# A change to a kernel

A Trainium2 kernel in Tile for eight cores. Each change is traced through the code before it is run; then its result is given, and at the end why.

## The inputs

From the reference program:

~~~python
D_MODEL = 2048
BATCH = 1
SEQ = 256
DEPTH = 2
GRID_W = 64
CTX_LEN = 256
N_MIXERS = 2
MIXER_MLA = 0
MIXER_FOURIER = 1
N_MLA_LAYERS = (DEPTH + 1) // 2
N_FNO_LAYERS = DEPTH // 2
N_HEADS = 16
Q_LORA = 512
KV_LORA = 512
QK_NOPE = 128
QK_ROPE = 64
V_DIM = 128
ROPE_BASE = 10000.0
Q_BLOCK = 128
SM_SCALE = (QK_NOPE + QK_ROPE) ** -0.5
FNO_GROUPS = 8
FNO_GROUP_DIM = D_MODEL // FNO_GROUPS
D_FF = 5632
CONV_W = 3
NORM_EPS = 1e-6
N_MOD = 6
kernel_name = "hybrid_mla_fnet_convffn_dit"
_drawn_inputs = setup_float32
def setup_float32(seed: int = 0) -> dict:
    key = jax.random.key(0)
    ks = jax.random.split(key, 20)
    nrm = jax.random.normal
    f32 = jnp.float32
    D = D_MODEL
    return {
        "x": nrm(ks[0], (BATCH, SEQ, D), f32),
        "c": nrm(ks[1], (BATCH, D), f32),
        "ctx": nrm(ks[2], (BATCH, CTX_LEN, D), f32),
        "c_ctx": nrm(ks[3], (D,), f32),
        "ada_w": nrm(ks[4], (DEPTH, D, N_MOD * D), f32) * D ** -0.5,
        "ada_b": nrm(ks[5], (DEPTH, N_MOD * D), f32) * 0.02,
        "norm1_g": 1.0 + 0.02 * nrm(ks[6], (DEPTH, D), f32),
        "norm2_g": 1.0 + 0.02 * nrm(ks[7], (DEPTH, D), f32),
        "mla_w_dqkv": nrm(ks[8], (N_MLA_LAYERS, D, Q_LORA + KV_LORA + QK_ROPE), f32) * D ** -0.5,
        "mla_q_norm_g": 1.0 + 0.02 * nrm(ks[9], (N_MLA_LAYERS, Q_LORA), f32),
        "mla_kv_norm_g": 1.0 + 0.02 * nrm(ks[10], (N_MLA_LAYERS, KV_LORA), f32),
        "mla_w_uq": nrm(ks[11], (N_MLA_LAYERS, Q_LORA, N_HEADS * (QK_NOPE + QK_ROPE)), f32) * Q_LORA ** -0.5,
        "mla_w_ukv": nrm(ks[12], (N_MLA_LAYERS, KV_LORA, N_HEADS * (QK_NOPE + V_DIM)), f32) * KV_LORA ** -0.5,
        "mla_w_o": nrm(ks[13], (N_MLA_LAYERS, N_HEADS * V_DIM, D), f32) * (N_HEADS * V_DIM) ** -0.5,
        "fno_w": nrm(ks[14], (N_FNO_LAYERS, D, D), f32) * D ** -0.5,
        "ffn_w_up": nrm(ks[15], (DEPTH, D, 2 * D_FF), f32) * D ** -0.5,
        "ffn_conv_w": nrm(ks[16], (DEPTH, CONV_W, 2 * D_FF), f32) * CONV_W ** -0.5,
        "ffn_conv_b": nrm(ks[17], (DEPTH, 2 * D_FF), f32) * 0.02,
        "ffn_w_down": nrm(ks[18], (DEPTH, D_FF, D), f32) * D_FF ** -0.5,
        "final_norm_g": 1.0 + 0.02 * nrm(ks[19], (D,), f32),
    }
def setup_float32(seed=0):
    import zlib
    import numpy as np
    out = dict(_drawn_inputs(seed))
    spreads = {}
    factors = {'norm1_g': 6.941,
     'norm2_g': 2.841,
     'mla_q_norm_g': 8.0,
     'mla_kv_norm_g': 8.0,
     'ffn_conv_b': 3.589,
     'final_norm_g': 2.922}
    for name, (base, spread) in spreads.items():
        noise = np.random.default_rng([zlib.crc32(name.encode()), seed]).standard_normal(out[name].shape)
        drawn = base * np.exp(spread * noise) if base else spread * noise
        out[name] = __import__('jax').numpy.asarray(drawn.astype(out[name].dtype))
    for name, factor in factors.items():
        out[name] = (out[name] * factor).astype(out[name].dtype)
    return out
def setup_inputs():
    return {k: jnp.asarray(v).astype(jnp.bfloat16) for k, v in setup_float32(0).items()}
~~~

## The kernel

This version passes the check below. Parts that the changes do not touch are left out, as marked.

~~~python
import numpy as np
import ml_dtypes
import concourse.bass as bass
import concourse.tile as tile
from concourse import mybir
BF = mybir.dt.bfloat16
F32 = mybir.dt.float32
F16 = mybir.dt.float16
ALU = mybir.AluOpType
ACTF = mybir.ActivationFunctionType
AX = mybir.AxisListType
DEP = mybir.DependencyInfo(mybir.DependencyClass.Sync, mybir.DependencyReason.DATA)
G8 = [list(range(8))]
A8 = ("core_a", "core_b", "hbm")
D = 2048
EPS = 1e-6
DFF = 5632
FF = DFF // 8
SM = 192 ** -0.5
CAP = 1100000
def input_shard_spec():
    return {
# ... lines 23 to 34 left out
def _tables():
# ... lines 36 to 54 left out
    C, S = np.cos(th) / 16.0, np.sin(th) / 16.0
# ... lines 56 to 60 left out
class _K:
    def __init__(self, tc, ins, outs):
        self.tc, self.nc, self.ins, self.outs = tc, tc.nc, ins, outs
        self.loads = []
        self.q = []
        self.pending = None
        self.ncoll = 0
    def load(self, out, in_):
        self.q.append((out, in_))
    def mark(self, name):
        self.q.append(name)
    def gate(self, ins, name):
        self.pending = ins
        self.pump(name)
    def pump(self, name):
        while True:
            e = self.q.pop(0)
            if isinstance(e, str):
                assert e == name, (e, name)
                return
            i = self.issue(*e)
            if self.pending is not None:
                self.tc.add_manual_dep(i.ins, self.pending.ins.name, DEP, reason="gate")
                self.pending = None
    def issue(self, out, in_):
# ... lines 86 to 89 left out
        tot = n
        for prev, m in reversed(self.loads):
            tot += m
            if tot > CAP:
                self.tc.add_manual_dep(i.ins, prev.ins.name, DEP, reason="window")
# ... lines 95 to 97 left out
    def coll(self, outs, sems):
        self.ncoll += 1
        return self.tc.collective(replica_groups=G8, shared_outs=outs, sems=sems)
    def run(self):
        tc, nc, ins = self.tc, self.nc, self.ins
        early_np, trig_np, late_np, sel_np = _tables()
        early_d = nc.inline_tensor(early_np, name="early_tab")
        trig_d = nc.inline_tensor(trig_np, name="trig_tab")
        late_d = nc.inline_tensor(late_np, name="late_tab")
        self.sel_d = nc.inline_tensor(sel_np, name="sel_tab")
        import contextlib
        with contextlib.ExitStack() as st:
            P = lambda name, bufs=1: st.enter_context(tc.sbuf_pool(name=name, bufs=bufs))
            self.cp = P("const")
            self.wp = P("weights")
            self.tp = P("work", 2)
            self.psp = st.enter_context(tc.psum_pool(name="ps", bufs=6))
            self.psm = st.enter_context(tc.psum_pool(name="psm", bufs=1))
            ET = mybir.EngineType
            with tc.manual_schedule(engines={ET.PE, ET.Activation, ET.DVE, ET.Pool, ET.SP}):
                self.body(early_d, trig_d, late_d)
    def mm(self, shape=(128, 512), dt=F32):
        return self.psp.tile(list(shape), dt, name="mm", tag="mm")
    def sm(self, shape, dt=F32):
        return self.psm.tile(list(shape), dt, name="smt", tag="smt", bufs=2)
    def warm(self, n):
        ps = self.sm([128, 256])
        for _ in range(int(2 * n)):
            self.nc.tensor.matmul(ps[:], self.fill[:, 0:128], self.fill[:], start=True, stop=True)
    def body(self, early_d, trig_d, late_d):
        tc, nc, ins = self.tc, self.nc, self.ins
        cp, wp, tp = self.cp, self.wp, self.tp
        V, A, T, PL = nc.vector, nc.scalar, nc.tensor, nc.gpsimd
        T_ = lambda shape, dt, name, tag=None: cp.tile(list(shape), dt, name=name, tag=tag or name)
# ... lines 132 to 140 left out
        PL.dma_start(out=rc_[0:16, :], in_=ins["c"].rearrange("o (k p) -> (o k) p", p=128))
        PL.dma_start(out=rc_[16:32, :], in_=ins["c_ctx"].rearrange("(k p) -> k p", p=128))
        A.dma_start(out=early[:], in_=early_d[:, :])
        rows = T_([28, 128], BF, "rows")
        rowsB = T_([14, 128], BF, "rowsB")
        PL.dma_start(out=rows[0:4, :], in_=ins["norm1_g"].rearrange("l (t p) -> (l t) p", p=128))
# ... lines 147 to 155 left out
        pls = [wp.tile([128, 8, 192 + 64 * i], F16, name=f"pl{i}", tag=f"dnw{i}", bufs=1) for i in range(2)]
        rc1 = [wp.tile([128, 8, 192 + 64 * i], F16, name=f"rc1{i}", tag="dnw2" if i else "late", bufs=1) for i in range(2)]
        G = {}
        ada = {}
        def load_ada(l, m, halves=None, brk=None, at=2):
            if halves:
                hs_ = [wp.tile([128, 8, 256], BF, name="adah", tag=t, bufs=1) for t in halves]
                sl = lambda k: (hs_[k // 8], k % 8)
            else:
                w = wp.tile([128, 16, 256], BF, name="adaw", tag="adaw", bufs=3)
                sl = lambda k: (w, k)
            src = ins["ada_w"][l, :, m * 2048 : (m + 1) * 2048][:, bass.ds(pid * 256, 256)]
            src = src.rearrange("(k p) n -> p k n", p=128)
            for q in range(4):
                t, o = sl(q * 4)
                if q == at and brk:
                    self.mark(brk)
                self.load(t[:, o : o + 4, :], src[:, q * 4 : q * 4 + 4, :])
            ada[l, m] = lambda k, c: sl(k)[0][:, sl(k)[1], c * 128 : (c + 1) * 128]
        load_ada(0, 1)
        wdq = wp.tile([128, 2, 1152], BF, name="wdq", tag="wdq", bufs=1)
# ... lines 177 to 180 left out
        wuq = wp.tile([128, 4, 512], BF, name="wuq")
        usrc = ins["mla_w_uq"].rearrange("o (t p) n -> p (o t) n", p=128)
        self.load(wuq[:, :, 0:384], usrc)
        wukv = wp.tile([128, 4, 512], BF, name="wukv", tag="wukv", bufs=1)
# ... lines 185 to 194 left out
        def load_col(w, src):
            for q in range(4):
                self.load(w[:, q * 4 : q * 4 + 4, :], src[:, q * 4 : q * 4 + 4, :])
        load_ada(0, 2)
        wo = wp.tile([128, 16, 256], BF, name="wo", tag="wo", bufs=1)
        wsrc = ins["mla_w_o"].rearrange("o (t p) n -> p (o t) n", p=128)
        load_ada(0, 4, brk='c')
# ... lines 202 to 204 left out
        dnt = wp.tile([128, 2048], BF, name="dnt")
        def load_up(l, g, marks={}):
            c0, n, vo = ((0, 256, 256), (256, 448, 512))[g]
            w = wp.tile([128, 16, vo + n], BF, name=f"up{g}", tag=f"up{g}", bufs=1)
            wv = w[:].rearrange("p (r t) n -> p t r n", t=2)
            m = (4, 2)[g]
            i = 0
            for t in range(2):
                for r0 in range(0, 8, m):
                    for h in range(2):
                        if i in marks:
                            self.mark(marks[i])
                        i += 1
                        src = ins["ffn_w_up"][l][:, h * DFF : (h + 1) * DFF][:, bass.ds(pid * FF + c0, n)]
                        src = src.rearrange("(r t p) n -> p t r n", t=2, p=128)[:, t, r0 : r0 + m, :]
                        self.load(wv[:, t, r0 : r0 + m, h * vo : h * vo + n], src)
            up[l, g] = w
        def load_dn(l):
            src = ins["ffn_w_down"][l]
            ws = []
            for jj in range(3):
                w = wp.tile([128, 2 if jj < 2 else 1, 2048], BF, name="dnw", tag=f"dnw{jj}", bufs=1)
                for q in range(2 if jj < 2 else 1):
                    j = jj * 2 + q
                    for c in range(2):
                        cs_ = slice(c * 1024, (c + 1) * 1024)
                        self.load(w[:, q, cs_], src[j * 128 : (j + 1) * 128, cs_])
                    ws.append(w[:, q, :])
            self.load(dnt[0:64, :], src[640:704, :])
            ws.append(dnt[:])
            dn[l] = ws
        ones = T_([128, 128], BF, "ones")
        V.memset(ones[:], 1.0)
        mhalf = T_([128, 4], F32, "mhalf")
# ... lines 239 to 266 left out
        n1g = lambda l: vec[:, 2 * l : 2 + 2 * l]
# ... lines 268 to 272 left out
        mods = {}
        gps = {}
        def gemv_mm(l, m, both=False):
            w = ada[l, m]
            n = 2 if both else 1
            ps = self.sm([128, 2, 2])
            for t in range(2):
                for k in range(16):
                    T.matmul(ps[:, t, 0:n], w(k, t), cs[:, k, 0:n],
                             start=k == 0, stop=k == 15)
            gps[l, m] = ps
        def gemv_add(l, m, both=False, out=None):
            ps = gps[l, m]
            o = out if out is not None else T_([128, 2, 2], F32, f"mod{l}{m}")
            b = adabv[:, l, m, :]
            if both:
                V.tensor_tensor(o[:], ps[:], b.unsqueeze(2).broadcast_to([128, 2, 2]), ALU.add)
            else:
                V.tensor_tensor(o[:, :, 0], ps[:, :, 0], b, ALU.add)
            mods[l, m] = o
            return o
        def gemv(l, m, both=False, out=None):
            gemv_mm(l, m, both)
            return gemv_add(l, m, both, out)
        def gvec(l, m, g, name, both=False, k=float(D) ** 0.5):
            o = mods[l, m]
            r = T_([128, 2, 2], F32, name)
            gs = T_([128, 2], F32, name + "s")
            V.tensor_scalar(gs[:], g, k, None, ALU.mult)
            for t in range(2):
                n = 2 if both else 1
                V.tensor_scalar(r[:, t, 0:n], o[:, t, 0:n], 1.0, gs[:, t : t + 1], ALU.add, ALU.mult)
            return r
# ... lines 306 to 324 left out
        gemv_add(0, 1, both=True)
# ... lines 326 to 332 left out
        with self.coll([r[:] for r in rc1] + [bpr[:]], 3) as cc:
            def wkv(t, c0):
                return wdq[:, t, c0 : c0 + 128]
            def dq(i, k):
                ev = A.copy if i else V.tensor_copy
                pl = pls[i]
                if k == 0:
                    ps = self.mm([128, 2, 256])
                    for j2 in range(2):
                        j = 2 * i + j2
                        for t in range(2):
                            T.matmul(ps[:, j2, :], wdq[:, t, j * 128 : (j + 1) * 128], hs[:, t, 256:512],
                                     start=t == 0, stop=t == 1)
                    ev(pl[:, :, 0:192].rearrange("p r (j f) -> p r j f", j=2)[:, :, :, 0:32],
                       ps[:].rearrange("p j (r i) -> p r j i", r=8))
                else:
                    ps = self.mm()
                    c0 = 512 + (2 * i + k - 1) * 128
                    for t in range(2):
                        T.matmul(ps[:], wkv(t, c0), hs[:, t, :], start=t == 0, stop=t == 1)
                    dst = pl[:, :, (k - 1) * 96 + 32 : k * 96] if k < 3 else pl[:, :, 192:256]
                    return ev(dst.rearrange("p r (g i) -> p r g i", g=2), v_kv(ps[:]))
            sstot = T_([128, 4], F32, "sstot")
# ... lines 356 to 358 left out
            V.tensor_scalar(r1l[:], sstot[:], 1.0 / D, EPS, ALU.mult, ALU.add)
            PL.tensor_copy(wdq[:, :, 1088:1152], wdq[:, :, 1024:1088])
            PL.tensor_tensor(r1t[:], r1l[:], mhalf[:], ALU.pow)
            incs = []
            for k in range(4):
                for i in ((1, 0) if k < 3 else (1,)):
                    last = dq(i, k)
                if k == 1:
# ... lines 367 to 378 left out
            def send1(i):
                incs.append(cc.remote_dma_broadcast_einops(rc1[i][:], pls[i][:], remote_sem=cc.sems[i],
                                                           rearrange="R p S f -> S p R f"))
            send1(0)
            xT = T_([128, 2, 256], BF, "xT")
            V.tensor_copy(xT[:], xps_[0][:])
            gemv_mm(0, 0, both=True)
            self.warm(5)
            shr = T_([128, 2, 2], F16, "shr")
            for v in range(2):
                V.tensor_tensor(shr[:, :, 1 - v], gps[0, 0][:, :, v], adabv[:, 0, 0, :], ALU.add)
            psB = self.sm([128, 14])
            for j in range(4):
                for t in range(2):
                    T.matmul(psB[:, 3 * j : 3 * j + 1], wdq[:, t, j * 128 : (j + 1) * 128], shr[:, t, 1:2],
                             start=t == 0, stop=t == 1)
            for j in range(5):
                c0 = 512 + j * 128
                o = 3 * j + 1 if j < 4 else 12
                for t in range(2):
                    T.matmul(psB[:, o : o + 2], wkv(t, c0), shr[:, t, :], start=t == 0, stop=t == 1)
            self.warm(1.5)
            bp = T_([128, 14], F16, "bp")
            last = V.tensor_copy(bp[:], psB[:])
            self.gate(last, 'c')
            incb = cc.remote_dma_broadcast_einops(bpr[:], bp[:], remote_sem=cc.sems[2], repeat="R p f -> S p R f")
            send1(1)
# ... lines 406 to 415 left out
            V.tensor_copy(epsr[:], psE[:])
            qrz = {}
            for h in range(2):
                qrz[h] = T_([128, 256], F16, f"qrz{h}")
                PL.memset(qrz[h][:], 0.0)
            PL.memset(act[64:128, 5, :], 0.0)
            PL.tensor_copy(wuq[:, :, 384:512].rearrange("p j (h f) -> p j h f", h=2),
                           wuq[:, :, 0:384].rearrange("p j (h f) -> p j h f", h=2)[:, :, :, 128:192])
            cc.wait_inc(cc.sems[0], inc0, acquire=[rc1[0][:]])
            cc.wait_inc(cc.sems[2], incb, acquire=[bpr[:]])
            cc.wait_inc(cc.sems[1], inc, acquire=[rc1[1][:]])
        load_ada(0, 3)
        load_up(0, 0, {4: 'd'})
        self.mark('e')
        load_up(0, 1)
        load_dn(0)
        load_ada(0, 5)
        load_ada(1, 1)
        load_ada(1, 0)
        late = wp.tile([128, 2048], BF, name="late", tag="late", bufs=1)
        self.load(late[:, 0:1024], late_d[:, :])
        fno = wp.tile([128, 16, 256], BF, name="fno", tag="wo", bufs=1)
        load_col(fno, ins["fno_w"].rearrange("o (t p) n -> p (o t) n", p=128))
        load_ada(1, 2, halves=("wdq", "wukv"))
        load_ada(1, 4, halves=("wuq", "adax"), brk='f', at=1)
        self.mark('g')
        load_ada(1, 3)
        self.mark('h')
        load_up(1, 0, {4: 'i'})
        load_up(1, 1)
        load_dn(1)
        load_ada(1, 5)
        self.mark('j')
        rc2 = T_([128, 8, 448], F16, "rc2", "B0")
        with self.coll([rc2[:]], 1) as cc:
            vps = self.sm([128, 14], BF)
            T.transpose(vps[:], rowsB[:, :], ident[0:14, 0:14])
            V.tensor_copy(vecB[:], vps[:])
            for g in range(3):
                base = 4 if g == 0 else 8
                V.tensor_copy(gg[:, :, g], vecB[:, base : base + 4])
            csq = T_([128, 384], BF, "csq")
# ... lines 458 to 481 left out
            V.tensor_scalar(r2l[:], psC[:], 1.0 / 512, epsr[:], ALU.mult, ALU.add)
            PL.tensor_tensor(r2[:], r2l[:], mhalf[0:96, 0:1], ALU.pow)
            psK = self.sm([128, 32])
            T.matmul(psK[:], rotT, krx[:], start=True, stop=True)
# ... lines 486 to 498 left out
            last = V.tensor_tensor(m2[:, 0:384].rearrange("p (j f) -> p j f", j=4),
                            cg[:].rearrange("p (j g) i -> p j (g i)", g=3),
                            psR[:].unsqueeze(1).broadcast_to([128, 4, 96]), ALU.mult)
            self.gate(last, 'd')
            inc = cc.remote_dma_broadcast_einops(rc2[:], m2[:], remote_sem=cc.sems[0], repeat="R p f -> S p R f")
            PL.memset(dnt[64:128, :], 0.0)
            cvr = T_([8, 1408], BF, "cvr", "S0")
            for (nm, r0, n) in (("ffn_conv_w", 0, 6), ("ffn_conv_b", 6, 2)):
                src = ins[nm]
                src = src.rearrange("l k (h f) -> (l k) h f", h=2) if n == 6 else src.rearrange("l (h f) -> l h f", h=2)
                PL.dma_start(out=cvr[r0 : r0 + n, 0:1280].rearrange("a (h f) -> a h f", h=2),
                             in_=src[:, :, bass.ds(gpid * FF, 640)])
                PL.dma_start(out=cvr[r0 : r0 + n, 1280:1408].rearrange("a (h f) -> a h f", h=2),
                             in_=src[:, :, bass.ds(gpid * FF + 640, 64)])
            cc.wait_inc(cc.sems[0], inc, acquire=[rc2[:]])
        def conv_vecs():
            cvv = T_([128, 11, 8], F32, "cvv")
            cvp = self.sm([128, 11, 8], BF)
            for ct in range(11):
                o = 1280 if ct == 10 else (ct % 2) * 640 + (ct // 2) * 128
                T.transpose(cvp[:, ct, :], cvr[:, o : o + 128], ident[0:8, 0:8])
            V.tensor_copy(cvv[:], cvp[:])
            self.cw = lambda l, k, ct: cvv[:, ct, l * 3 + k : l * 3 + k + 1]
            self.cb = lambda l, ct: cvv[:, ct, 6 + l : 7 + l]
            for l in range(2):
                csum[l] = T_([128, 11], F32, f"csum{l}")
                V.tensor_reduce(csum[l][:], cvv[:, :, l * 3 : l * 3 + 3], AX.X, ALU.add)
        csum = {}
        self.warm(9)
        ckvc = T_([128, 4, 8, 64], F16, "ckvc", "S1")
        for j in range(4):
            PL.tensor_copy(ckvc[:, j, :, :], rc2[:, :, j * 96 + 32 : j * 96 + 96])
        cq = lambda j: rc2[:, :, j * 96 : j * 96 + 32]
        ckv = lambda j: rc2[:, :, j * 96 + 32 : j * 96 + 96]
        qn, kn = {}, {}
        qr_ps = self.mm([128, 256])
        for j in range(4):
            T.matmul(qr_ps[:], wuq[:, j, 384:512], cq(j), start=j == 0, stop=j == 3)
        qr = T_([128, 256], F16, "qr")
        A.copy(qr[:], qr_ps[:])
        def qproj(h):
            ps = self.mm([128, 256])
            for j in range(4):
                T.matmul(ps[:], wuq[:, j, h * 192 : h * 192 + 128], cq(j), start=j == 0, stop=j == 3)
            qn[h] = T_([128, 256], F16, f"qn{h}")
            V.tensor_copy(qn[h][:], ps[:])
        def kproj(h):
            ps = self.mm()
            for j in range(4):
                T.matmul(ps[:], wukv[:, j, h * 256 : h * 256 + 128], ckv(j), start=j == 0, stop=j == 3)
            kn[h] = T_([128, 512], F16, f"kn{h}")
            A.copy(kn[h][:], ps[:])
        qproj(0)
        kproj(0)
        rot_ps = self.sm([128, 256])
        T.matmul(rot_ps[:], rotT, qr[:], start=True, stop=True)
        t1 = tp.tile([128, 256], F32, name="t1", bufs=1)
        t2 = tp.tile([128, 256], F32, name="t2", bufs=1)
        V.tensor_tensor(t1[:], qr[:], cosT, ALU.mult)
        V.tensor_tensor(t2[:], rot_ps[:], sinT, ALU.mult)
        for h in range(2):
            V.tensor_tensor(qrz[h][h * 64 : h * 64 + 64, :], t1[h * 64 : h * 64 + 64, :],
                            t2[h * 64 : h * 64 + 64, :], ALU.add)
        qproj(1)
        kproj(1)
        vt = T_([128, 4, 256], BF, "vt", "xtok")
        vr = lambda j: wukv[:, j, :].rearrange("p (h f) -> p h f", h=2)[:, :, 128:256]
        oall = [T_([128, 8, 256], BF, f"oall{h}", f"A{h}") for h in range(2)]
        om = [T_([128, 256], BF, f"om{h}") for h in range(2)]
        blocks = [(h, qt) for h in range(2) for qt in range(2)]
        pTs = [T_([128, 4, 256], BF, f"pTt{h}", f"pT{h}") for h in range(2)]
        pss, nms, ps_, dgs, pts = {}, {}, {}, {}, {}
        def scores(b):
            h, qt = b
            ps = self.mm()
            qs = slice(qt * 128, (qt + 1) * 128)
            T.matmul(ps[:], qn[h][:, qs], kn[h][:], start=True, stop=False)
            T.matmul(ps[:], qrz[h][:, qs], rc2[:, :, 384:448], start=False, stop=True)
            pss[b] = ps
        def soft1(b):
            mx = tp.tile([128, 1], F32, name="mx", bufs=4)
            V.tensor_reduce(mx[:], pss[b][:], AX.X, ALU.max)
            nm = tp.tile([128, 1], F32, name="nm", bufs=4)
            V.tensor_scalar(nm[:], mx[:], -SM, None, ALU.mult)
            p = tp.tile([128, 512], BF, name="p", bufs=4)
            su = tp.tile([128, 1], F32, name="su", bufs=4)
            A.activation(p[:], pss[b][:], ACTF.Exp, bias=nm[:], scale=SM, accum_out=su[:])
            ps_[b], nms[b] = p, su
        def soft2(b):
            ri = tp.tile([128, 1], F32, name="ri", bufs=4)
            V.reciprocal(ri[:], nms[b][:])
            dg = tp.tile([128, 128], BF, name="dg", bufs=4)
            V.tensor_scalar(dg[:], ident, ri[:], None, ALU.mult)
            dgs[b] = dg
        def soft3(b):
            h, qt = b
            pt = self.mm([128, 4, 128])
            for kt in range(4):
                T.matmul(pt[:, kt, :], ps_[b][:, kt * 128 : (kt + 1) * 128], dgs[b][:], start=True, stop=True)
            pts[b] = pt
        def soft4(b):
            h, qt = b
            qs = slice(qt * 128, (qt + 1) * 128)
            (A.copy if qt else V.tensor_copy)(pTs[h][:, :, qs], pts[b][:])
        vps_ = {}
        def vproj(kp):
            ps = self.mm([128, 2, 256])
            for k2 in range(2):
                kt = kp * 2 + k2
                for j in range(4):
                    T.matmul(ps[:, k2, :], ckvc[:, j, 2 * kt : 2 * kt + 2, :], vr(j),
                             start=j == 0, stop=j == 3)
            vps_[kp] = ps
        def vcopy(kp):
            A.copy(vt[:, kp * 2 : kp * 2 + 2, :], vps_[kp][:])
        with self.coll([o[:] for o in oall], 2) as cc:
            for b in blocks:
                scores(b)
            vproj(0)
            vproj(1)
            def pv(h):
                ops = self.mm([128, 256])
                for kt in range(4):
                    T.matmul(ops[:], vt[:, kt, h * 128 : (h + 1) * 128], pTs[h][:, kt, :], start=kt == 0, stop=kt == 3)
                last = A.copy(om[h][:], ops[:])
                if h:
                    self.gate(last, 'e')
                return cc.remote_dma_broadcast_einops(oall[h][:], om[h][:], remote_sem=cc.sems[h],
                                                      repeat="R p f -> S p R f")
# ... lines 628 to 637 left out
            soft2((1, 0))
            soft4((0, 0))
            soft3((1, 0))
            gemv_mm(0, 2)
            soft4((0, 1))
            soft2((1, 1))
            soft3((1, 1))
            pv(0)
            gemv_mm(0, 4)
            soft4((1, 0))
            soft4((1, 1))
            inc = pv(1)
            gemv_add(0, 2)
            gemv_add(0, 4)
            G2 = gvec(0, 4, n2g(0), "G2_0")
            gemv(0, 3)
            conv_vecs()
            self.warm(1.5)
            for h in range(2):
                cc.wait_inc(cc.sems[h], inc, acquire=[oall[h][:]])
        A.activation(dum[:, 3:4], dum[:, 2:3], ACTF.Silu)
        def colproj(w, src, pp, done):
            for h in range(2):
                for t in range(2):
                    for r in range(8):
                        T.matmul(pp[t][:], w[:, 2 * r + h, t * 128 : (t + 1) * 128], src[h][:, r, :],
                                 start=h == 0 and r == 0, stop=h == 1 and r == 7)
                    if h:
                        done(t)
        cw_ = lambda *a: self.cw(*a)
        cb_ = lambda *a: self.cb(*a)
        def ssq_tok(sq):
            ps = self.sm([128, 2])
            for s in range(2):
                for t in range(2):
                    T.matmul(ps[:, s : s + 1], sq[:, t, s * 128 : (s + 1) * 128], ones[:, 0:1],
                             start=t == 0, stop=t == 1)
            return ps
        def rstd_tok(view, name):
            tot = T_([128, 2], F32, name + "t")
            V.tensor_reduce(tot[:], view.rearrange("p r s -> p s r"), AX.X, ALU.add)
            r = T_([128, 2], F32, name)
            tote = T_([128, 2], F32, name + "e")
            V.tensor_scalar(tote[:], tot[:], D * EPS, None, ALU.add)
            PL.tensor_tensor(r[:], tote[:], mhalf[:, 0:2], ALU.pow)
            return r
        def ffn(l, proj, g1, res, x, Gm, gate, out, gap1, gap2, post, late_gate=None, tail=None):
            pay = [T_([128, 258], BF, f"h2p{l}{t}") for t in range(2)]
            for t in range(2):
                V.memset(pay[t][:, 257:258], 0.0)
            rcv = [T_([128, 8, 258], BF, f"h2r{l}{t}", f"{'BA'[l]}{t}") for t in range(2)]
            ssr_ = T_([128, 8, 2], BF, f"ssr{l}")
            rG = T_([128, 2, 256], F32, f"rG{l}", "pT0")
            gG = T_([128, 2, 1], F32, f"gG{l}")
            V.tensor_tensor(gG[:], g1[:, :, 0:1], Gm[:, :, 0:1], ALU.mult)
            for t in range(2):
                V.tensor_scalar(rG[:, t, :], res(t), Gm[:, t, 0:1], None, ALU.mult)
            if l == 0:
                for t in range(2):
                    V.tensor_copy(pay[t][:, 256:257], mods[l, 3][:, t, 0:1])
            ssy = T_([128, 2], BF, f"ssy{l}")
            sq = tp.tile([128, 2, 256], BF, name="sqx", tag="sqx")
            with self.coll([r[:] for r in rcv] + [ssr_[:]], 3) as cc:
                pp = [self.mm([128, 256]) for _ in range(2)]
                incs = []
                def done(t):
                    V.scalar_tensor_tensor(pay[t][:, 0:256], pp[t][:], gG[:, t, :], rG[:, t, :], ALU.mult, ALU.add)
                    if l == 1 and t == 0:
                        gemv(l, 3)
                        for t2 in range(2):
                            V.tensor_copy(pay[t2][:, 256:257], mods[l, 3][:, t2, 0:1])
                    incs.append(cc.remote_dma_broadcast_einops(rcv[t][:], pay[t][:], remote_sem=cc.sems[t],
                                                               repeat="R p f -> S p R f"))
                    V.scalar_tensor_tensor(x[:, t, :], pp[t][:], g1[:, t, 0:1], res(t), ALU.mult, ALU.add)
                    A.activation(sq[:, t, :], x[:, t, :], ACTF.Square)
                proj(pp, done)
                inc = incs[0]
                self.warm(2)
                ps = ssq_tok(sq)
                self.gate(V.tensor_copy(ssy[:], ps[:]), 'fj'[l])
                inc2 = cc.remote_dma_broadcast_einops(ssr_[:], ssy[:], remote_sem=cc.sems[2], repeat="R p f -> S p R f")
                for t in range(2):
                    cc.wait_inc(cc.sems[t], inc, acquire=[rcv[t][:]])
                cc.wait_inc(cc.sems[2], inc2, acquire=[ssr_[:]])
            for f in gap1:
                f()
            if tail:
                for t in range(2):
                    V.tensor_scalar(xF[:, t, :], x[:, t, :], fg[:, t : t + 1], None, ALU.mult)
            rt = rstd_tok(ssr_[:], f"rf{l}")
            dgf = T_([128, 2, 128], F32, f"dgf{l}", "dgf")
            for s in range(2):
                V.tensor_scalar(dgf[:, s, :], ident, rt[:, s : s + 1], None, ALU.mult)
            sv, ups = {}, {}
            def up_mm(ct, t):
                if t == 0:
                    ups[ct] = self.mm([128, 257])
                g, o = (0, (ct % 2) * 256 + (ct // 2) * 128) if ct < 4 else (1, 384 if ct == 10 else (ct % 2) * 512 + (ct // 2 - 2) * 128)
                w = up[l, g]
                for r in range(8):
                    T.matmul(ups[ct][:], w[:, 2 * r + t, o : o + 128], rcv[t][:, r, 0:257],
                             start=t == 0 and r == 0, stop=t == 1 and r == 7)
# ... lines 740 to 744 left out
            rb = T_([128, 256], F32, f"rb{l}", "kn1")
            A.copy(rb[:], rps[:])
            st = {}
            def conv1(ct):
                ps = ups[ct]
                v = tp.tile([128, 258], F32, name="vt_", bufs=3)
                V.tensor_tensor(v[:, 1:257], ps[:, 0:256], rb[:], ALU.mult)
                V.tensor_scalar(v[:, 0:258:257], ps[:, 256:257].broadcast_to([128, 2]), -1.0, None, ALU.mult)
                bb = tp.tile([128, 1], F32, name="bb", bufs=4)
                V.scalar_tensor_tensor(bb[:], ps[:, 256:257], csum[l][:, ct : ct + 1], cb_(l, ct), ALU.mult, ALU.add)
                a0 = tp.tile([128, 256], F32, name="a0", bufs=3)
                A.activation(a0[:], v[:, 1:257], ACTF.Identity, scale=cw_(l, 1, ct), bias=bb[:])
                st[ct] = (v, a0)
            def conv2(ct):
                v, a0 = st[ct]
                a1 = tp.tile([128, 256], F32, name="a1", bufs=2)
                V.scalar_tensor_tensor(a1[:], v[:, 0:256], cw_(l, 0, ct), a0[:], ALU.mult, ALU.add)
                a2 = tp.tile([128, 256], BF, name="a2", bufs=5)
                V.scalar_tensor_tensor(a2[:], v[:, 2:258], cw_(l, 2, ct), a1[:], ALU.mult, ALU.add)
                sv[ct] = a2
                if ct == 10:
                    sg = tp.tile([64, 256], BF, name="sgt", bufs=1)
                    A.activation(sg[:], a2[64:128, :], ACTF.Silu)
                    sv["g"] = sg
                elif ct % 2:
                    sg = tp.tile([128, 256], BF, name="sg", bufs=2)
                    A.activation(sg[:], a2[:], ACTF.Silu)
                    sv["g"] = sg
            def conv3(ct):
                if ct == 10:
                    V.tensor_tensor(act[0:64, 5, :], sv[10][0:64, :], sv["g"][:], ALU.mult)
                elif ct % 2:
                    V.tensor_tensor(act[:, ct // 2, :], sv[ct - 1][:], sv["g"][:], ALU.mult)
            for ct in range(13):
                if ct == 7:
                    PL.tensor_copy(up[l, 1][:, :, 448:512], up[l, 1][:, :, 896:960])
                if ct < 11:
                    if ct == 4:
# ... lines 783 to 800 left out
            SL = ((0, slice(0, 256)), (1, slice(0, 128)), (1, slice(128, 256)))
            def ysum_mm(i, s=None):
                sl = SL[i][1]
                cs_ = slice(s * 128, s * 128 + 128) if s is not None else slice(0, sl.stop - sl.start)
                ps = self.mm([128, cs_.stop - cs_.start])
                for r in range(8):
                    T.matmul(ps[:], ident, parts[i][1][:, r, cs_], start=r == 0, stop=r == 7)
                sums[i, s] = (SL[i][0], cs_ if s is not None else sl, ps)
            def ysum_ev(i, s=None):
                t, sl, ps = sums[i, s]
                V.scalar_tensor_tensor(out[:, t, sl], ps[:], gate[:, t, 0:1], x[:, t, sl], ALU.mult, ALU.add)
                post(t, sl)
            def ysum(i, s=None):
                ysum_mm(i, s)
                ysum_ev(i, s)
            with self.coll([p[1] for p in parts] + (tail.outs if tail else []), 8 if tail else 3) as cc:
                dps, incs = {}, []
                def send(i):
                    incs.append(cc.remote_dma_broadcast_einops(parts[i][1], parts[i][0], remote_sem=cc.sems[i],
                                                               rearrange="R p S f -> S p R f"))
                def down_mm(t, s2, js):
                    if js[0] == 0:
                        dps[s2] = self.mm([128, 2, 256])
                    ps = dps[s2]
                    for q in range(2):
                        f0 = (s2 * 2 + q) * 256 + t * 128
                        for j in js:
                            T.matmul(ps[:, q, :], Wd[j][:, f0 : f0 + 128], act[:, j, :],
                                     start=j == 0 and q == 0, stop=j == 5 and q == 1)
                for s2 in range(4):
                    down_mm(0, s2, (0, 1, 2, 3))
                if l == 0:
                    PL.tensor_scalar(late[:, 1024:1536].rearrange("p (t n) -> p t n", t=2),
                                     late[:, 0:1024].rearrange("p (t n) -> p t n", t=2)[:, :, 256:512], -1.0, None, ALU.mult)
                if late_gate:
                    late_gate()
                for s2 in range(4):
                    down_mm(0, s2, (4, 5))
                    (V.tensor_copy if s2 % 2 else A.copy)(yp[:, s2 * 2 : s2 * 2 + 2, :], dps[s2][:])
                send(0)
                for u in range(2):
                    for s4 in range(2):
                        ps = self.mm([128, 4, 128])
                        for q in range(4):
                            f0 = (s4 * 4 + q) * 256 + 128
                            for j in range(6):
                                T.matmul(ps[:, q, :], Wd[j][:, f0 : f0 + 128], act[:, j, u * 128 : (u + 1) * 128],
                                         start=j == 0, stop=j == 5)
                        last = (V.tensor_copy if s4 % 2 else A.copy)(yp1[:, u, s4 * 4 : s4 * 4 + 4, :], ps[:])
                    send(1 + u)
                if l == 0:
                    self.gate(last, 'g')
                cc.wait_inc(cc.sems[0], incs[0], acquire=[parts[0][1]])
                if tail:
                    cc.wait_inc(cc.sems[1], incs[1], acquire=[parts[1][1]])
                    ysum_mm(0, 0)
                    tail.xg(sums[0, 0])
                    ysum_mm(1)
                    tail.xg(sums[1, None])
                    ysum_mm(0, 1)
                    tail.send(cc, 0)
                    tail.xg(sums[0, 1])
                    ysum_ev(0, 0)
                    tail.send(cc, 1)
                    ysum_ev(1)
                    ysum_ev(0, 1)
                    cc.wait_inc(cc.sems[2], incs[2], acquire=[parts[2][1]])
                    ysum_mm(2)
                    tail.ssq(cc, 0)
                    ysum_ev(2)
                    tail.xg(sums[2, None])
                    tail.ssq(cc, 1)
                    tail.send(cc, 2)
                    tail.finish(cc)
                    return
                ysum(0)
                for f in gap2:
                    f()
                cc.wait_inc(cc.sems[1], incs[1], acquire=[parts[1][1]])
                ysum(1)
                cc.wait_inc(cc.sems[2], incs[2], acquire=[parts[2][1]])
            ysum(2)
        x1 = T_([128, 2, 256], F32, "x1")
        x2 = T_([128, 2, 256], F32, "x2")
        def mod1(m, g=None):
            def f():
                gemv(1, m)
                if g is not None:
                    G[m] = gvec(1, m, g, f"G{m}b")
            return f
        gemv5 = T_([128, 2, 2], F32, "mod05")
        hf = T_([128, 2, 256], BF, "hf", "dgf")
        shf = T_([128, 2], BF, "shf")
        sqf = tp.tile([128, 2, 256], BF, name="sqx", tag="sqx")
        def hf_ev(t):
            V.tensor_scalar(hf[:, t, :], x2[:, t, :], G[1][:, t, 0:1], None, ALU.mult)
        def post0(t, sl):
            A.activation(sqf[:, t, sl], x2[:, t, sl], ACTF.Square)
        ffn(0, lambda *a: colproj(wo, oall, *a), mods[0, 2], lambda t: xT[:, t, :], x1, G2, gemv5, x2,
            [], [mod1(1, n1g(1)), lambda: hf_ev(0)], post0, lambda: gemv(0, 5, out=gemv5))
        sspay = T_([128, 2], BF, "sspay")
        ssr = T_([128, 8, 2], BF, "ssr")
        with self.coll([ssr[:]], 1) as cc:
            hf_ev(1)
            ps = ssq_tok(sqf)
            self.gate(V.tensor_copy(sspay[:], ps[:]), 'h')
            inc = cc.remote_dma_broadcast_einops(ssr[:], sspay[:], remote_sem=cc.sems[0], repeat="R p f -> S p R f")
            cc.wait_inc(cc.sems[0], inc, acquire=[ssr[:]])
        csd = late[:, 0:1024].rearrange("p (t n) -> p t n", t=2)
        nsn = late[:, 1024:1536].rearrange("p (t n) -> p t n", t=2)
        dps = []
        for s in range(2):
            ps = self.mm()
            for t in range(2):
                T.matmul(ps[:], hf[:, t, s * 128 : (s + 1) * 128], csd[:, t, :], start=t == 0, stop=t == 1)
            dps.append(ps)
        gemv_mm(1, 0)
        gemv_mm(1, 2)
        rtf = rstd_tok(ssr[:], "rtf")
        tv2 = lambda ap, t: ap.rearrange("p (c n) -> p c n", c=2)[:, :, t * 128 : (t + 1) * 128]
        abt = [T_([128, 2, 2, 128], BF, f"ab{t}", ("hs", "xtok")[t]) for t in range(2)]
        for t in range(2):
            V.tensor_scalar(abt[t][:, 1, :, :], tv2(dps[1][:], t), rtf[:, 1:2], None, ALU.mult)
            A.activation(abt[t][:, 0, :, :], tv2(dps[0][:], t), ACTF.Copy, scale=rtf[:, 0:1])
            if t == 0:
                gemv_add(1, 0)
                V.tensor_scalar(shf[:], mods[1, 0][:, :, 0], 16.0, None, ALU.mult)
        fm = [T_([128, 256], BF, f"fm{t}") for t in range(2)]
        fall = [T_([128, 8, 256], BF, f"fall{t}", f"B{t}") for t in range(2)]
        with self.coll([f[:] for f in fall], 2) as cc:
            for t in range(2):
                ps = self.mm([128, 256])
                for s in range(2):
                    T.matmul(ps[:], abt[t][:, s, 0, :], csd[:, s, 0:256], start=s == 0, stop=False)
                    T.matmul(ps[:], abt[t][:, s, 1, :], nsn[:, s, :],
                             start=False, stop=False)
                for k in range(2):
                    T.matmul(ps[:, 0:1], csd[:, k, t * 128 : (t + 1) * 128], shf[:, k : k + 1],
                             start=False, stop=k == 1)
                last = A.copy(fm[t][:], ps[:])
                if t:
                    self.gate(last, 'i')
                inc = cc.remote_dma_broadcast_einops(fall[t][:], fm[t][:], remote_sem=cc.sems[t],
                                                     repeat="R p f -> S p R f")
            for t in range(2):
                cc.wait_inc(cc.sems[t], inc, acquire=[fall[t][:]])
        gemv_add(1, 2)
        mod1(4, n2g(1))()
        self.warm(3)
        x3 = T_([128, 2, 256], F32, "x3", "x1")
        x4 = T_([128, 2, 256], F32, "x4", "x2")
        mod15 = T_([128, 2, 2], F32, "mod15")
        fg = T_([128, 2], F32, "fg")
        V.tensor_scalar(fg[:], vecB[:, 12:14], float(D) ** 0.5, None, ALU.mult)
        xg = T_([128, 2, 256], BF, "xg", "trig")
        sqe = tp.tile([128, 2, 256], BF, name="sqx", tag="sqx")
        gF = T_([128, 2], F32, "gF")
        xF = T_([128, 2, 256], F32, "xF", "pT1")
        def tail_prep():
            gemv(1, 5, out=mod15)
            V.tensor_tensor(gF[:], mod15[:, :, 0], fg[:], ALU.mult)
        def post1(t, sl):
            A.activation(sqe[:, t, sl], x4[:, t, sl], ACTF.Square)
        fsp = [T_([128, 2], BF, f"fsp{s}") for s in range(2)]
        fsr = [T_([128, 8, 2], BF, f"fsr{s}") for s in range(2)]
        fp = [T_([128, 256 if i == 0 else 128], BF, f"fpay{i}", ("om0", "om1", "fm0")[i]) for i in range(3)]
        fr = [wp.tile([128, 8, 256 if i == 0 else 128], BF, name=f"frcv{i}", tag=("wo", "late", "wuq")[i], bufs=1)
              for i in range(3)]
# ... lines 969 to 972 left out
        class Tail:
            outs = [f[:] for f in fsr] + [f[:] for f in fr]
            def xg(_, e):
                t, sl, ps = e
                V.scalar_tensor_tensor(xg[:, t, sl], ps[:], gF[:, t : t + 1], xF[:, t, sl], ALU.mult, ALU.add)
            def send(_, cc, i):
                ts = (range(2), (0,), (1,))[i]
                sl = slice(128, 256) if i else slice(0, 128)
                tps = self.mm([128, 128 * len(ts)], BF)
                for n, t in enumerate(ts):
                    T.transpose(tps[:, n * 128 : (n + 1) * 128], xg[:, t, sl], ident)
                (V.tensor_copy if i == 2 else A.copy)(fp[i][:], tps[:])
                fin[i] = cc.remote_dma_broadcast_einops(fr[i][:], fp[i][:], remote_sem=cc.sems[3 + i], repeat="R p f -> S p R f")
            def ssq(_, cc, s):
                ps = self.sm([128, 1])
                for t in range(2):
                    T.matmul(ps[:], sqe[:, t, s * 128 : (s + 1) * 128], ones[:, 0:1], start=t == 0, stop=t == 1)
                V.tensor_copy(fsp[s][:, 0:1], ps[:])
                fin[3 + s] = cc.remote_dma_broadcast_einops(fsr[s][:], fsp[s][:], remote_sem=cc.sems[6 + s], repeat="R p f -> S p R f")
            def finish(_, cc):
                for s in range(2):
                    cc.wait_inc(cc.sems[6 + s], fin[3 + s], acquire=[fsr[s][:]])
                    tot = T_([128, 1], F32, f"rtlt{s}")
                    V.tensor_reduce(tot[:], fsr[s][:], AX.XY, ALU.add)
                    V.tensor_scalar(tot[:], tot[:], D * EPS, None, ALU.add)
                    rt = T_([128, 1], F32, f"rtl{s}")
                    PL.tensor_tensor(rt[:], tot[:], mhalf[:, 0:1], ALU.pow)
                    ots = [T_([128, 4, 256], BF, f"ot{s}{c}", f"{'SA'[c]}{s}") for c in range(2)]
                    for i in ((0,), (1, 2))[s]:
                        cc.wait_inc(cc.sems[3 + i], fin[i], acquire=[fr[i][:]])
                        fs_ = slice(0, 256) if i == 0 else slice((i - 1) * 128, i * 128)
                        for c in range(2):
                            cr = slice(4 * c, 4 * c + 4)
                            V.tensor_scalar(ots[c][:, :, fs_], fr[i][:, cr, :], rt[:], None, ALU.mult)
                            if i != 1:
                                (A if c else nc.sync).dma_start(out=od[:, s, cr, :], in_=ots[c][:])
        ffn(1, lambda *a: colproj(fno, fall, *a), mods[1, 2], lambda t: x2[:, t, :], x3, G[4], mod15, x4,
            [], [], post1, tail_prep, Tail())
def kernel(tc: tile.TileContext, ins: dict, outs: list) -> None:
    _K(tc, ins, outs).run()
~~~

## The check

Each version is built for the chip and then run in the instruction-level simulator with its race detector on. The run must end, and the outputs must be finite and agree with the reference within bounds. A version can fail by a data race, a semaphore race, a deadlock, NaN or inf, wrong values, a read of memory that it has not written, or a refusal by the build. The simulator fills memory that was never written with NaN and refuses most reads of bytes that still belong to an earlier tile. Tile gives a tile its slot at its first write; tiles of one tag take their slots in the order in which the code first writes them, while other ready work may be reordered; a deadlock over slots is found when the kernel is built.

## Change 1, to the kernel above

~~~diff
--- before.py
+++ after.py
@@ -436,11 +436,9 @@
         self.load(late[:, 0:1024], late_d[:, :])
         fno = wp.tile([128, 16, 256], BF, name="fno", tag="wo", bufs=1)
         load_col(fno, ins["fno_w"].rearrange("o (t p) n -> p (o t) n", p=128))
-        load_ada(1, 2, halves=("wdq", "wukv"))
-        load_ada(1, 4, halves=("wuq", "adax"), brk='f', at=1)
-        self.mark('g')
-        load_ada(1, 3)
-        self.mark('h')
+        load_ada(1, 2, halves=("wdq", "wukv"), brk='f', at=3)
+        load_ada(1, 4, halves=("wuq", "adax"), brk='g')
+        load_ada(1, 3, brk='h')
         load_up(1, 0, {4: 'i'})
         load_up(1, 1)
         load_dn(1)
@@ -541,7 +539,7 @@
             for j in range(4):
                 T.matmul(ps[:], wuq[:, j, h * 192 : h * 192 + 128], cq(j), start=j == 0, stop=j == 3)
             qn[h] = T_([128, 256], F16, f"qn{h}")
-            V.tensor_copy(qn[h][:], ps[:])
+            (A.copy if h else V.tensor_copy)(qn[h][:], ps[:])
         def kproj(h):
             ps = self.mm()
             for j in range(4):
@@ -557,10 +555,9 @@
         V.tensor_tensor(t1[:], qr[:], cosT, ALU.mult)
         V.tensor_tensor(t2[:], rot_ps[:], sinT, ALU.mult)
         for h in range(2):
-            V.tensor_tensor(qrz[h][h * 64 : h * 64 + 64, :], t1[h * 64 : h * 64 + 64, :],
+            (PL if h else V).tensor_tensor(qrz[h][h * 64 : h * 64 + 64, :], t1[h * 64 : h * 64 + 64, :],
                             t2[h * 64 : h * 64 + 64, :], ALU.add)
         qproj(1)
-        kproj(1)
         vt = T_([128, 4, 256], BF, "vt", "xtok")
         vr = lambda j: wukv[:, j, :].rearrange("p (h f) -> p h f", h=2)[:, :, 128:256]
         oall = [T_([128, 8, 256], BF, f"oall{h}", f"A{h}") for h in range(2)]
@@ -612,7 +609,10 @@
         def vcopy(kp):
             A.copy(vt[:, kp * 2 : kp * 2 + 2, :], vps_[kp][:])
         with self.coll([o[:] for o in oall], 2) as cc:
-            for b in blocks:
+            for b in blocks[:2]:
+                scores(b)
+            kproj(1)
+            for b in blocks[2:]:
                 scores(b)
             vproj(0)
             vproj(1)
@@ -644,15 +644,15 @@
             soft3((1, 1))
             pv(0)
             gemv_mm(0, 4)
+            gemv_add(0, 2)
+            conv_vecs()
             soft4((1, 0))
             soft4((1, 1))
             inc = pv(1)
-            gemv_add(0, 2)
             gemv_add(0, 4)
             G2 = gvec(0, 4, n2g(0), "G2_0")
             gemv(0, 3)
-            conv_vecs()
-            self.warm(1.5)
+            self.warm(3)
             for h in range(2):
                 cc.wait_inc(cc.sems[h], inc, acquire=[oall[h][:]])
         A.activation(dum[:, 3:4], dum[:, 2:3], ACTF.Silu)
@@ -681,7 +681,7 @@
             V.tensor_scalar(tote[:], tot[:], D * EPS, None, ALU.add)
             PL.tensor_tensor(r[:], tote[:], mhalf[:, 0:2], ALU.pow)
             return r
-        def ffn(l, proj, g1, res, x, Gm, gate, out, gap1, gap2, post, late_gate=None, tail=None):
+        def ffn(l, proj, g1, res, x, Gm, gate, out, gap1, gap2, gap3, post, late_gate=None, tail=None):
             pay = [T_([128, 258], BF, f"h2p{l}{t}") for t in range(2)]
             for t in range(2):
                 V.memset(pay[t][:, 257:258], 0.0)
@@ -854,19 +854,19 @@
                 if tail:
                     cc.wait_inc(cc.sems[1], incs[1], acquire=[parts[1][1]])
                     ysum_mm(0, 0)
+                    ysum_ev(0, 0)
                     tail.xg(sums[0, 0])
                     ysum_mm(1)
+                    ysum_ev(1)
                     tail.xg(sums[1, None])
                     ysum_mm(0, 1)
+                    tail.ssq(cc, 0)
                     tail.send(cc, 0)
                     tail.xg(sums[0, 1])
-                    ysum_ev(0, 0)
+                    ysum_ev(0, 1)
                     tail.send(cc, 1)
-                    ysum_ev(1)
-                    ysum_ev(0, 1)
                     cc.wait_inc(cc.sems[2], incs[2], acquire=[parts[2][1]])
                     ysum_mm(2)
-                    tail.ssq(cc, 0)
                     ysum_ev(2)
                     tail.xg(sums[2, None])
                     tail.ssq(cc, 1)
@@ -878,6 +878,8 @@
                     f()
                 cc.wait_inc(cc.sems[1], incs[1], acquire=[parts[1][1]])
                 ysum(1)
+                for f in gap3:
+                    f()
                 cc.wait_inc(cc.sems[2], incs[2], acquire=[parts[2][1]])
             ysum(2)
         x1 = T_([128, 2, 256], F32, "x1")
@@ -897,7 +899,7 @@
         def post0(t, sl):
             A.activation(sqf[:, t, sl], x2[:, t, sl], ACTF.Square)
         ffn(0, lambda *a: colproj(wo, oall, *a), mods[0, 2], lambda t: xT[:, t, :], x1, G2, gemv5, x2,
-            [], [mod1(1, n1g(1)), lambda: hf_ev(0)], post0, lambda: gemv(0, 5, out=gemv5))
+            [], [mod1(1, n1g(1)), lambda: hf_ev(0)], [mod1(0)], post0, lambda: gemv(0, 5, out=gemv5))
         sspay = T_([128, 2], BF, "sspay")
         ssr = T_([128, 8, 2], BF, "ssr")
         with self.coll([ssr[:]], 1) as cc:
@@ -914,17 +916,14 @@
             for t in range(2):
                 T.matmul(ps[:], hf[:, t, s * 128 : (s + 1) * 128], csd[:, t, :], start=t == 0, stop=t == 1)
             dps.append(ps)
-        gemv_mm(1, 0)
-        gemv_mm(1, 2)
+        V.tensor_scalar(shf[:], mods[1, 0][:, :, 0], 16.0, None, ALU.mult)
+        self.warm(5)
         rtf = rstd_tok(ssr[:], "rtf")
         tv2 = lambda ap, t: ap.rearrange("p (c n) -> p c n", c=2)[:, :, t * 128 : (t + 1) * 128]
         abt = [T_([128, 2, 2, 128], BF, f"ab{t}", ("hs", "xtok")[t]) for t in range(2)]
         for t in range(2):
             V.tensor_scalar(abt[t][:, 1, :, :], tv2(dps[1][:], t), rtf[:, 1:2], None, ALU.mult)
             A.activation(abt[t][:, 0, :, :], tv2(dps[0][:], t), ACTF.Copy, scale=rtf[:, 0:1])
-            if t == 0:
-                gemv_add(1, 0)
-                V.tensor_scalar(shf[:], mods[1, 0][:, :, 0], 16.0, None, ALU.mult)
         fm = [T_([128, 256], BF, f"fm{t}") for t in range(2)]
         fall = [T_([128, 8, 256], BF, f"fall{t}", f"B{t}") for t in range(2)]
         with self.coll([f[:] for f in fall], 2) as cc:
@@ -944,7 +943,7 @@
                                                      repeat="R p f -> S p R f")
             for t in range(2):
                 cc.wait_inc(cc.sems[t], inc, acquire=[fall[t][:]])
-        gemv_add(1, 2)
+        gemv(1, 2)
         mod1(4, n2g(1))()
         self.warm(3)
         x3 = T_([128, 2, 256], F32, "x3", "x1")
@@ -990,13 +989,16 @@
                 V.tensor_copy(fsp[s][:, 0:1], ps[:])
                 fin[3 + s] = cc.remote_dma_broadcast_einops(fsr[s][:], fsp[s][:], remote_sem=cc.sems[6 + s], repeat="R p f -> S p R f")
             def finish(_, cc):
+                rts = []
                 for s in range(2):
                     cc.wait_inc(cc.sems[6 + s], fin[3 + s], acquire=[fsr[s][:]])
                     tot = T_([128, 1], F32, f"rtlt{s}")
                     V.tensor_reduce(tot[:], fsr[s][:], AX.XY, ALU.add)
                     V.tensor_scalar(tot[:], tot[:], D * EPS, None, ALU.add)
-                    rt = T_([128, 1], F32, f"rtl{s}")
-                    PL.tensor_tensor(rt[:], tot[:], mhalf[:, 0:1], ALU.pow)
+                    rts.append(T_([128, 1], F32, f"rtl{s}"))
+                    PL.tensor_tensor(rts[s][:], tot[:], mhalf[:, 0:1], ALU.pow)
+                for s in range(2):
+                    rt = rts[s]
                     ots = [T_([128, 4, 256], BF, f"ot{s}{c}", f"{'SA'[c]}{s}") for c in range(2)]
                     for i in ((0,), (1, 2))[s]:
                         cc.wait_inc(cc.sems[3 + i], fin[i], acquire=[fr[i][:]])
@@ -1007,6 +1009,6 @@
                             if i != 1:
                                 (A if c else nc.sync).dma_start(out=od[:, s, cr, :], in_=ots[c][:])
         ffn(1, lambda *a: colproj(fno, fall, *a), mods[1, 2], lambda t: x2[:, t, :], x3, G[4], mod15, x4,
-            [], [], post1, tail_prep, Tail())
+            [], [], [], post1, tail_prep, Tail())
 def kernel(tc: tile.TileContext, ins: dict, outs: list) -> None:
     _K(tc, ins, outs).run()
~~~

### Trace

1. The diff, hunk by hunk.
- Loads: mark `'f'` moves into `load_ada(1, 2)` at q=3, `'g'` into `load_ada(1, 4)` at q=2, `'h'` into `load_ada(1, 3)` at q=2. Tags: wdq, wukv, wuq, adax, adaw.
- `qproj(1)` evacuates on ScalarE, and `qrz[1]`'s add goes to GpSimd.
- `kproj(1)` moves into the `oall` collective, between the two pairs of `scores`. Tag mm.
- `gemv_add(0, 2)` and `conv_vecs()` move before `soft4((1, 0))`; the warm grows to 3. Tag smt.
- `ffn` gains `gap3`; `mod1(0)` runs there for l=0. `gemv_mm(1, 0)` and its add leave the Fourier part; a warm replaces them; `shf` moves up.
- `gemv(1, 2)` is now whole, after the `fall` collective.
- The tail's `ysum_ev` and `ssq(cc, 0)` run earlier.
- `finish` splits into two loops.

2. Marks. `pump` asserts `e == name`, so would the order still match? The queue now holds ..., `'e'`, up(0,1), dn(0), (0,5), (1,1), (1,0), late, fno, (1,2) q0-q2, `'f'`, (1,2) q3, (1,4) q0-q1, `'g'`, (1,4) q2-q3, (1,3) q0-q1, `'h'`, (1,3) q2-q3, four pieces of up(1,0), `'i'`. Gates fire as `'fj'[0]`, `'g'`, `'h'`, `'i'`, `'fj'[1]`. Each interval holds at least three loads, so `self.pending` is consumed by the first. The assertion holds.

3. Is every weight written before the code reads it?
- (1,0) is complete at gate `'f'`; `gap3` comes later in the same ffn.
- (1,2) is complete at `'g'`; `gemv(1, 2)` follows `'i'`.
- (1,4) is complete at `'h'`; `mod1(4, n2g(1))()` follows `'i'`.
- (1,3) is complete at `'i'`; `gemv(l, 3)` in `done(0)` of ffn 1 comes before `'j'` but after `'i'`.

All writes precede their reads in code.

4. Slots of those loads. On tag adaw (3 slots) the tail of the sequence is (0,3), (0,5), (1,1), (1,0), (1,3), (1,5). Tile (1,3) needs one older tile gone: (0,5), read by `late_gate` in ffn 0, before gate `'h'`. (1,0) needs (0,3), read in the attention collective. (1,5) needs (1,1), read in gap2. The half tiles wait for old readers: wdq from the first projections, wukv from `vproj`, wuq from `qproj`, all earlier. `wuq` is first written at `'g'` instead of `'f'`; `fr[2]`, also tag wuq, is written only in ffn 1, after `mod1(4)` read it. `issue` is partly unseen; its printed dependence points only to earlier loads (`prev`). No backward wait appears.

5. `(PL if h else V).tensor_tensor(qrz[h][64:128], t1[64:128], t2[64:128])`: is a GpSimd operand in PSUM? `t1` and `t2` are `tp.tile` SBUF tiles; `rot_ps` is read by `V.tensor_tensor(t2[:], rot_ps[:], sinT, ALU.mult)`. The Trainium skill states that GpSimd cannot access PSUM, and here it does not. The preceding `PL.memset(qrz[h][:], 0.0)` writes the same partitions with the same cores, and Tile tracks that overlap and the one with `scores`. `A.copy(qn[1], ps)` reads PSUM into an SBUF F16 tile, legal for ScalarE.

6. `kproj(1)`. Do the six mm slots still suffice? First writes: qr, q0, k0, q1, s00, s01, k1, s10, s11, v0, v1. At v1 the four scores and v0 may be live, five tiles, if the projections are evacuated. k1's reader `A.copy(kn[h][:], ps[:])` comes in code before every `soft1` activation, and needs only `kproj(1)`'s matmuls, which sit behind s01 on TensorE. Under strict rotation v1 would take s00's slot and wait for `soft1((0, 0))`; that needs only s00. The soft1/vcopy calls lie in lines left out. `kn[1]` is written before `scores((1, 0))` reads it. No cycle follows from printed lines.

7. `conv_vecs` earlier, two smt slots. `gemv_mm(0, 2)` takes X, `gemv_mm(0, 4)` takes Y, `cvp` must take X. X is freed by `gemv_add(0, 2)`, emitted just before on VectorE. VectorE work ahead of it ends with `soft2((1, 1))`, which needs an exponential, not the transposes. Then `V.tensor_copy(cvv[:], cvp[:])` waits for the TensorE transposes, which sit before `pv(1)`. Had the add stayed after `conv_vecs`, both slots would be held; here the moved add releases one. `gemv(0, 3)` then finds Y freed by `gemv_add(0, 4)`, emitted before it. `cvr` is filled by the GpSimd DMAs in the previous collective. The `self.cw` lambdas are set long before ffn uses them.

8. `soft4((1, 0))` now stands behind the `csum` reductions on VectorE; those need `cvv` only. `pv(1)` waits for both `soft4` copies. `om`, `oall` and the semaphores are unchanged: `inc` is still pv(1)'s, with waits on both sems.

9. `gap3` positional arguments: call 0 passes `[]`, the gap2 list, `[mod1(0)]`, `post0`, the lambda; call 1 passes three empty lists, `post1`, `tail_prep`, `Tail()`. They match the new signature. `mod1(0)` with `g=None` runs `gemv(1, 0)` and sets `mods[1, 0]`. In ffn 0, `ysum(1)` is complete in code, smt use there is short-lived, and the path to the `sems[2]` wait needs nothing from a later instruction. `V.tensor_scalar(shf[:], mods[1, 0][:, :, 0], ...)` reads after that, and `shf` precedes the `fm` matmuls.

10. `self.warm(5)` takes one smt slot with no reader, released after its own ten matmuls. `gemv(1, 2)` then `mod1(4)` each write, read and release. `mods[1, 2]` exists before it is passed to ffn 1.

11. Tail, run by hand. `ysum_mm(0, 0)` gives t=0, columns 0:128; `ysum_ev(0, 0)` writes x4 and `sqe[:, 0, 0:128]`. `ysum_mm(1)` gives t=1, 0:128; `ysum_ev(1)` writes `sqe[:, 1, 0:128]`. `ssq(cc, 0)` reads exactly these two. For s=1 the sources are (0,1) and part 2, both evaluated before `ssq(cc, 1)`. At most four of the tail's sums and `tps` tiles are live together, against six slots. Could VectorE block? Its `ssq` copy waits for TensorE, which waits for ScalarE's Squares, which wait for the two earlier VectorE evaluations: all earlier in code. `gF`, `xF`, `mod15` come from earlier lines.

12. PSUM sharing: `xg` and `ysum_ev` both read the sum on VectorE; the Squares read x4 in SBUF. No second engine enters that bank.

13. `finish`: waits are sems 6, 7, then 3, 4, 5. `fin[3]`, `fin[4]`, `fin[0..2]` are all set before `tail.finish(cc)`, and no send follows a wait on 7, so no core holds back what a peer needs. `rts[0]` and `rts[1]` are separate tiles, each written before its scaling; `ots` keep tags S0/A0 then S1/A1. The column of `fsp` not copied here is untouched by the change (its setup is left out).

14. Weighing. No race, missing write or cycle was found. The riskiest new access is `cvp` in one of two smt slots while `gemv_mm(0, 4)` still holds the other; the moved `gemv_add(0, 2)` closes it. The residual doubt is the unseen soft1/vcopy order after the reordered scores. The forecast is a pass.

Verdict before the run: it passes the check (chance of passing: 87 in 100).

### Result

The version passed the check.

## Why change 1 passed

A near version deadlocked:

~~~text
concourse.bass_interp.DeadlockException: Deadlock detected!
Tile smt_784 (needed by I-785, InstMatmult from kernel.py::517) is waiting for a slot of tag 'smt' (without tag= or offset=, a tile's tag is its name) of pool 'psm' (bufs=2); all of that tag's slots are held by smt_700, smt_750.
If the tiles on a line above must be live at the same time, raise bufs= for their tag or give some of them another tag.
Core 0, ins I-786, InstMatmult from kernel.py::517 deadlocked waiting for instruction I-785, InstMatmult from kernel.py::517 to start in instruction I-786
[cut]
~~~

From that version to this one:

~~~diff
--- before.py
+++ after.py
@@ -645,9 +645,9 @@
             pv(0)
             gemv_mm(0, 4)
+            gemv_add(0, 2)
             conv_vecs()
             soft4((1, 0))
             soft4((1, 1))
             inc = pv(1)
-            gemv_add(0, 2)
             gemv_add(0, 4)
             G2 = gvec(0, 4, n2g(0), "G2_0")
~~~

The tightest place is the `bufs=2` that `sm` passes for tag `smt`. `gemv_mm(0, 2)` and `gemv_mm(0, 4)` each take one slot, and a slot returns only when its `gemv_add` has read it on VectorE. The tile `cvp` in `conv_vecs()` is the third.

In this version `gemv_add(0, 2)` is written ahead of `conv_vecs()`. VectorE reaches it without needing the transposes, so one slot frees, `T.transpose(cvp[:, ct, :], ...)` can start, and `V.tensor_copy(cvv[:], cvp[:])` follows.

In the near version that add stood after `pv(1)`. The scheduling is manual over PE and DVE, so VectorE kept the written order: the `cvv` copy waited for the transposes, the transposes waited for a slot, and both readers that could free one, `gemv_add(0, 2)` and `gemv_add(0, 4)`, stood behind the copy. The message shows the wait for the slot: `smt_784`, needed by I-785, waits while all slots are held by `smt_700` and `smt_750`. The message names no variables, but by the line numbers of the diffs `kernel.py::517` is the `T.transpose` in `conv_vecs`, so `smt_784` is `cvp`; the two tiles of the tag still unread there are `gps[0, 2]` and `gps[0, 4]`.

The rule, from the message and the code: with manual order, when all of a tag's slots are held, a reader that frees one of them must precede, on its engine, any instruction that depends on the next tile of that tag.

The trace in hindsight. The forecast was right. Step 7 decided it: it counted two `smt` slots, gave both to the `gemv_mm` calls and said "Had the add stayed after `conv_vecs`, both slots would be held", which is what the near version's message reports.

Step 5 is false in "writes the same partitions with the same cores". Pool cores count from the operand's start partition: the memset starts at 0, so core 4 writes partitions 64 to 79, while the add starts at 64, so core 0 does. The pass settles nothing about that on a chip.

Step 12 is false in "No second engine enters that bank": TensorE writes the sums there, before VectorE reads them.

Step 6's doubt about `soft1` and `vcopy` rested on left-out lines; the pass settles that no slot deadlock arises.

To carry over. When a manually ordered change moves a helper that takes a tile of a two-slot tag, list which tiles hold the slots at that point and check that a freeing read stands earlier on its engine than the helper's own reader.
